# A change to a kernel

A Trainium2 kernel in raw Bass. Each change is traced through the code before it is run; then its result is given, and at the end why.

## The inputs

From the reference program:

~~~python
D_MODEL = 1024
BATCH = 1
SEQ = 512
DEPTH = 2
N_EVEN = (DEPTH + 1) // 2
N_ODD = DEPTH // 2
D_FF = 2816
POOL_WINDOWS = (2, 4, 8, 16)
POOL_GROUPS = len(POOL_WINDOWS)
POOL_DIM = D_MODEL // 2
POOL_GROUP_DIM = POOL_DIM // POOL_GROUPS
MLA_HEADS = 8
QK_NOPE_DIM = D_MODEL // 16
QK_ROPE_DIM = D_MODEL // 32
QK_HEAD_DIM = QK_NOPE_DIM + QK_ROPE_DIM
V_HEAD_DIM = D_MODEL // 16
Q_LORA_RANK = 3 * D_MODEL // 8
KV_LORA_RANK = D_MODEL // 4
ROPE_THETA = 10000.0
Q_BLOCK = 128
MIX_IN_EVEN = POOL_DIM + Q_LORA_RANK + KV_LORA_RANK + QK_ROPE_DIM
MIX_OUT_EVEN = POOL_DIM + MLA_HEADS * V_HEAD_DIM
CONV_DIM = D_MODEL
CONV_WIDTH = 3
NORM_EPS = 1e-6
DEPTH_2 = 1
MIX_WIDTH = D_MODEL
FNET_WIDTH = MIX_WIDTH // 2
FNET_GROUPS = 4
FNET_GROUP_DIM = FNET_WIDTH // FNET_GROUPS
HEAD_DIM = 64
N_Q_HEADS = (MIX_WIDTH - FNET_WIDTH) // HEAD_DIM
N_KV_HEADS = 2
GQA_GROUP = N_Q_HEADS // N_KV_HEADS
ATTN_WIDTH = N_Q_HEADS * HEAD_DIM
KV_WIDTH = N_KV_HEADS * HEAD_DIM
GRID_W = 64
def setup_inputs(seed=0):
    out = dict(first_inputs(seed))
    for name, value in second_inputs(seed + 1).items():
        if name != "x":
            out[name + "_2"] = value
    return out
def setup_inputs(seed=0):
    import zlib
    import numpy as np
    out = dict(_drawn_inputs(seed))
    spreads = {}
    factors = {'a_q_a_norm': 8.0,
     'a_kv_a_norm': 5.697,
     'a_q_head_norm': 8.0,
     'a_k_head_norm': 8.0,
     'ffn1_norm_2': 4.35,
     'mix_norm_2': 3.957,
     'fnet_b_2': 29.45,
     'q_norm_2': 8.0,
     'k_norm_2': 8.0,
     'ffn2_norm_2': 4.732}
    for name, (base, spread) in spreads.items():
        noise = np.random.default_rng([zlib.crc32(name.encode()), seed]).standard_normal(out[name].shape)
        drawn = base * np.exp(spread * noise) if base else spread * noise
        out[name] = __import__('jax').numpy.asarray(drawn.astype(out[name].dtype))
    for name, factor in factors.items():
        out[name] = (out[name] * factor).astype(out[name].dtype)
    return out
~~~

## The kernel

This version passes the check below. Parts that the changes do not touch are left out, as marked.

~~~python
import math
from contextlib import ExitStack
import numpy as np
import concourse.bass as bass
from concourse import mybir
from concourse.alu_op_type import AluOpType as ALU
F = mybir.dt.float32
R = mybir.dt.float32r
ACT = mybir.ActivationFunctionType
AX = mybir.AxisListType.X
T = 512
D = 1024
KT = D // 128
EPS = 1e-6
# ... lines 15 to 29 left out
class Queue:
    def __init__(self, sem):
        self.sem, self.count, self.items = sem, 0, []
    def __call__(self, fn, *waits, inc=True):
        self.items.append((fn, [w for w in flat(waits)], inc))
# ... lines 35 to 38 left out
    def play(self, eng):
        seen = {}
        for fn, waits, inc in self.items:
            for sem, value in waits:
# ... lines 43 to 48 left out
def flat(waits):
    for w in waits:
# ... lines 51 to 56 left out
class Ring:
# ... lines 58 to 61 left out
    def take(self):
        i = self.next % len(self.items)
        self.next += 1
        assert not self.held[i], "its last user is not yet named"
        self.held[i] = True
        waits, self.tokens[i] = self.tokens[i], []
        return i, self.items[i], waits
    def free(self, i, *tokens):
        self.held[i] = False
        self.tokens[i] += list(tokens)
def build(nc, a, out):
    with ExitStack() as ctx:
# ... lines 74 to 81 left out
        X = sb("X", [128, KT, T], F)
        Xh = sb("Xh", [128, KT, T], R)
        Xl = sb("Xl", [128, KT, T], R)
# ... lines 85 to 91 left out
        half = sb("half", [128, 32], F)
        rb = Ring([sb(f"rb{i}", [128, T], F) for i in range(2)])
# ... lines 94 to 97 left out
        r4s = Ring([sb(f"r4{i}", [128, 4], F) for i in range(4)])
        banks = Ring([ctx.enter_context(nc.psum_tensor(f"bank{i}", [128, 512], F)) for i in range(8)])
# ... lines 100 to 102 left out
        ident = col("ident", 0, 128)
        t_par = (s_par, 16)
        sp(lambda e: e.dma_start(par[:, :], a["par"]).then_inc(s_par, 16), inc=False)
        for t in range(KT):
            sp(lambda e, t=t: e.dma_start(X[:, t, :], a["xT"][t * 128:(t + 1) * 128, :]).then_inc(s_x, 16), inc=False)
        t_x = (s_x, 16 * KT)
        t_ones = pool(lambda e: e.memset(ones[:, :], 1.0))
        t_half = pool(lambda e: e.memset(half[:, :], -0.5))
        t_identR = act(lambda e: e.activation(identR[:, :], ident, ACT.Copy), t_par)
        t_maskR = act(lambda e: e.activation(maskR[:, :], col("mask", 0, 128), ACT.Copy), t_par)
        def chunks(w, k0, k1, n0, n1, per=None):
            n = n1 - n0
            per = per or min(4, CAP // n)
            got = []
            for k in range(k0, k1, per * 128):
                top = min(k1, k + per * 128)
                full = (top - k) // 128
                parts = []
                if full:
                    parts.append((128, 0, full, w[k:k + full * 128, n0:n1].rearrange("(k p) n -> p k n", p=128)))
                if rest := (top - k) % 128:
                    src = w[k + full * 128:top, n0:n1].rearrange("(k p) n -> p k n", k=1)
                    parts.append((rest, full, 1, src))
                got.append((parts, n, full + (rest > 0)))
            return got
        def chunks_ffn(wg, wu, wd):
            f, got = wg.shape[1], []
            for n0 in range(0, f, 256):
                n1 = min(f, n0 + 256)
                got += chunks(wg, 0, D, n0, n1, 4) + chunks(wu, 0, D, n0, n1, 4)
            for n0 in range(0, D, 256):
                got += chunks(wd, 0, f, n0, n0 + 256)
            return got
# ... lines 136 to 143 stand in the diff
            stream += chunks(a["a_w_q_up"][0], 0, 384, n0, n1)
        stream += chunks(a["a_w_pool"][0].rearrange("g c d -> (g c) d"), 0, 512, 0, 128)
        for n0 in range(0, D, 256):
            stream += chunks(a["a_w_out"][0], 0, D, n0, n0 + 256)
        for w in ("ffn2", "ffn1"):
            l = 0 if w == "ffn2" else 1
            stream += chunks_ffn(a[w + "_w_gate"][l], a[w + "_w_up"][l], a[w + "_w_down"][l])
        for m in range(KT):
            for part in (1, 2, 0):
                n0 = part * D + m * 128
                stream += chunks(a["c_w_in"][0], 0, D, n0, n0 + 128, 8)
        for n0 in range(0, D, 256):
            stream += chunks(a["c_w_out"][0], 0, D, n0, n0 + 256)
        stream += chunks_ffn(a["ffn2_w_gate"][1], a["ffn2_w_up"][1], a["ffn2_w_down"][1])
        stream += chunks_ffn(a["ffn1_w_gate_2"], a["ffn1_w_up_2"], a["ffn1_w_down_2"])
        for n0 in (1024, 512, 768, 0, 256):
            stream += chunks(a["w_in_2"], 0, D, n0, n0 + 256, 4)
        stream += chunks(a["dft_c"], 0, 128, 0, 256)
        stream += chunks(a["dft_cs"], 0, T, 0, T)
        stream += chunks(a["dft_ss"], 0, T, 0, T)
        stream += chunks(a["fnet_w_2"].rearrange("g c d -> (g c) d"), 0, 512, 0, 128)
        for n0 in range(0, D, 256):
# ... lines 166 to 172 left out
        def fetch():
# ... lines 174 to 179 left out
            waits, raw_used[r] = raw_used[r], []
            for rows, k0, nk, src in parts:
                dst = raw[r][0:rows, k0 * width:(k0 + nk) * width].rearrange("p (k n) -> p k n", n=width)
                sp(lambda e, dst=dst, src=src, r=r: e.dma_start(dst, src).then_inc(s_raw[r], 16), waits, inc=False)
                raw_fill[r] += 16
            landed[n] = (s_raw[r], raw_fill[r])
        def split():
# ... lines 187 to 194 left out
            for rows, k0, nk, _ in parts:
                sl = slice(k0 * width, (k0 + nk) * width)
                src, hi, lo = raw[r][0:rows, sl], wh[s][0:rows, sl], wl[s][0:rows, sl]
                th = act(lambda e, hi=hi, src=src: e.activation(hi, src, ACT.Copy), landed[n], freed)
                tl = dve(lambda e, hi=hi, lo=lo, src=src: e.tensor_tensor(lo, src, hi.bitcast(F), ALU.subtract),
                         th, landed[n], freed)
                tokens += [th, tl]
# ... lines 202 to 204 left out
        def use_chunk():
            n = pos["use"]
            pos["use"] += 1
            while pos["split"] <= min(n + AHEAD, len(stream) - 1):
                split()
            _, width, nk = stream[n]
            s = n % N_SPLIT
            h = wh[s][:, :].rearrange("p (k n) -> p k n", n=width) if CAP % width == 0 else \
                wh[s][:, 0:nk * width].rearrange("p (k n) -> p k n", n=width)
            l = wl[s][:, :].rearrange("p (k n) -> p k n", n=width) if CAP % width == 0 else \
                wl[s][:, 0:nk * width].rearrange("p (k n) -> p k n", n=width)
            return h, l, nk, ready.pop(n)
# ... lines 217 to 224 stand in the diff
        x_used = []
        def square_into(src, n, cell, *waits):
            p = src.shape[0]
            if n == 0:
                i, buf, w = acc.take()
                tok = act(lambda e: e.activation(buf[0:p, :], src, ACT.Square), *waits, w)
                return (i, buf, tok)
            i, buf, prev = cell
            j, s, w = sq.take()
            t1 = act(lambda e: e.activation(s[0:p, :], src, ACT.Square), *waits, w)
            t2 = dve(lambda e: e.tensor_tensor(buf[:, :], buf[:, :], s[:, :], ALU.add), t1, prev)
            sq.free(j, t2)
            return (i, buf, t2)
        def x_ready(t, tok, gain):
            xs["tok"][t] = tok
            if gain is not None:
                g = col(gain, t)
                th = act(lambda e: e.activation(Xh[:, t, :], X[:, t, :], ACT.Copy, scale=g), tok, x_used, t_par)
                tl = dve(lambda e: e.scalar_tensor_tensor(Xl[:, t, :], X[:, t, :], g, Xh[:, t, :].bitcast(F),
# ... lines 244 to 246 left out
        def token_stats(cells, n):
            b, bank, w = banks.take()
            got = []
            for c, (i, buf, tok) in enumerate(cells):
                for t in range(4):
                    tp = pe(lambda e, c=c, t=t, buf=buf: e.matmul(
                        bank[:, 4 * c + t:4 * c + t + 1], buf[:, t * 128:(t + 1) * 128], ones[:, 0:1],
                        start=True, stop=True), w, tok, t_ones)
                acc.free(i, tp)
            for c in range(len(cells)):
                k, v, wv = small.take()
                t1 = dve(lambda e, c=c, v=v: e.tensor_scalar(v[:, 0:4], bank[:, 4 * c:4 * c + 4], 1.0 / n[c], EPS,
                                                             ALU.mult, ALU.add), tp, wv)
                banks.free(b, t1)
                m, r4, wr = r4s.take()
                t2 = pool(lambda e, v=v, r4=r4: e.tensor_tensor(r4[:, :], v[:, 0:4], half[:, 0:4], ALU.pow),
                          t1, t_half, wr)
                small.free(k, t2)
                got.append((m, r4, t2))
            return got
        norm = {}
# ... lines 268 to 289 left out
        def proj(widths, kt, hook=None, hi=None, lo=None, dep=None, tail=128):
            hi, lo, dep = hi or Xh, lo or Xl, dep or (lambda k: x_split[k])
            held = [banks.take() for _ in widths]
            k, toks = 0, []
            first = True
            while k < kt:
                h, l, nk, tok = use_chunk()
                for kk in range(nk):
                    p = tail if k + kk == kt - 1 else 128
                    for m, wd in enumerate(widths):
                        b, bank, w = held[m]
                        sl = slice(m * 128, m * 128 + wd)
                        last = k + kk == kt - 1
                        tp = mm3(bank[0:wd, :], h[0:p, kk, sl], l[0:p, kk, sl], hi[0:p, k + kk, :], lo[0:p, k + kk, :],
                                 first, last, w, tok, dep(k + kk), inc=last or (kk == nk - 1 and m == len(widths) - 1))
                        if last:
                            toks.append(tp)
                    first = False
                chunk_done(tp)
                k += nk
                if hook:
                    hook()
            return [(b, bank, tp) for (b, bank, _), tp in zip(held, toks)], tp
# ... lines 313 to 320 left out
        def residual(hi, lo, kt, dep, factor, gain, tail=128):
# ... lines 322 to 339 left out
        def ffn(f, gain_next):
            nt = -(-f // 128)
            tail = f - (nt - 1) * 128
            with ExitStack() as scope:
                old = fence()
                Hh = sb(f"Hh{pos['use']}", [128, nt, T], R, scope)
                Hl = sb(f"Hl{pos['use']}", [128, nt, T], R, scope)
                tmp = Ring([sb(f"ft{pos['use']}_{i}", [128, T], F, scope) for i in range(3)], old)
                hdep = [None] * nt
                hook = hooks(None, stats_a, stats_b)
                for n0 in range(0, f, 256):
# ... lines 351 to 354 left out
                    for m, wd in enumerate(widths):
# ... lines 356 to 367 left out
                        t4 = dve(lambda e, A=A, B=B, wd=wd: e.tensor_tensor(A[0:wd, :], A[0:wd, :], B[0:wd, :],
                                                                           ALU.mult), t2, t3)
                        tmp.free(j, t4)
                        t5 = act(lambda e, A=A, ht=ht, wd=wd: e.activation(Hh[0:wd, ht, :], A[0:wd, :], ACT.Copy),
                                 t4, old)
                        t6 = dve(lambda e, A=A, ht=ht, wd=wd: e.tensor_tensor(
                            Hl[0:wd, ht, :], A[0:wd, :], Hh[0:wd, ht, :].bitcast(F), ALU.subtract), t5, t4, old)
                        tmp.free(i, t6)
                        hdep[ht] = [t5, t6]
                end_norm()
                x_used[:] = [last]
                residual(Hh, Hl, nt, lambda k: hdep[k], 0.5, gain_next, tail)
        def split_tile(hi, lo, src, scale, *waits, func=None):
            th = act(lambda e: e.activation(hi, src, ACT.Copy, scale=scale), *waits)
            tl = dve(lambda e: e.scalar_tensor_tensor(lo, src, scale, hi.bitcast(F), ALU.mult, ALU.subtract),
                     th, *waits)
            return [th, tl]
        def split_plain(hi, lo, src, *waits):
            th = act(lambda e: e.activation(hi, src, ACT.Copy), *waits)
            tl = dve(lambda e: e.tensor_tensor(lo, src, hi.bitcast(F), ALU.subtract), th, *waits)
# ... lines 388 to 400 stand in the diff
                q = slice(i * 128, i * 128 + 128)
                tp = mm3(bank[:, 0:n], QTh[:, q], QTl[:, q], KTh[:, 0:n], KTl[:, 0:n], True, not causal, w, deps,
                         inc=True)
                if causal:
                    tp = pe(lambda e: e.matmul(bank[:, n - 128:n], identR[:, :], maskR[:, :], start=False, stop=True),
                            t_identR, t_maskR)
                if i == 3:
# ... lines 408 to 423 stand in the diff
                for c in range(n // 128):
# ... lines 425 to 436 stand in the diff
                for j in range(4):
                    q0 = 128 * j if causal else 0
                    vh, vl, tv = V(j)
# ... lines 440 to 459 stand in the diff
                def s(name, shape, dt):
                    return sb("a_" + name, shape, dt, scope)
                RB = s("RB", [128, 10, T], R)
                QT = Ring([s(f"QT{i}", [128, 2, T], R) for i in range(2)], old)
                KTr = Ring([s(f"KT{i}", [128, 2, T], R) for i in range(2)], old)
                Vh = s("Vh", [128, 4, T], R)
                Vl = s("Vl", [128, 4, T], R)
                qtm = s("qtm", [128, 4, 8, 96], F)
                ktm = s("ktm", [128, 4, 8, 96], F)
                Pr = Ring([s(f"P{i}", [128, T], F) for i in range(3)], old)
                zf = Ring([s(f"zf{i}", [128, T], F) for i in range(2)], old)
                krT = s("krT", [32, T], F)
                up, T1, T2 = (s(n, [128, 528], F) for n in ("up", "T1", "T2"))
                krm = s("krm", [128, 4, 32], F)
                krr = s("krr", [128, 4, 32], F)
                krs = s("krs", [128, 4, 32], F)
                tabs = s("tabs", [128, 4, 4, 32], F)
                gcol = s("gcol", [128, 1], F)
# ... lines 478 to 484 left out
                for n, g in ((0, "gq"), (2, "gk")):
# ... lines 486 to 490 left out
                    t_tab.append(dve(lambda e, n=n, g2=g2: e.tensor_tensor(tabs[:, n + 1, :, 0:16], sin[:, :, 0:16], g2,
                                                                          ALU.mult), t_par, old))
                    t_tab.append(dve(lambda e, n=n, g1=g1: e.tensor_tensor(tabs[:, n + 1, :, 16:32], sin[:, :, 16:32],
                                                                          g1, ALU.mult), t_par, old))
                t_gc = dve(lambda e: e.tensor_tensor(gcol[:, :], col("kqcol", 0), col("kqcol", 1), ALU.mult), t_par, old)
                t_zero = [pool(lambda e, b=b: e.memset(b[:, 0:16], 0.0), old) for b in (up, T1, T2)]
                hook = hooks(None, stats_a, stats_b)
                lat = [None] * 5
                cells = [None, None]
                lath = [RB[:, i, :] for i in range(5)]
                latl = [RB[:, 5 + i, :] for i in range(5)]
                def latent(n, b, bank, tok):
                    _, r, tr = norm["rb"]
                    i, z, w = zf.take()
                    t1 = dve(lambda e: e.tensor_tensor(z[:, :], bank[:, :], r[:, :], ALU.mult), tok, tr, w)
                    banks.free(b, t1)
                    norm["uses"].append(t1)
                    g = col("qa", n) if n < 3 else col("kva", n - 3)
                    lat[n] = split_tile(lath[n], latl[n], z[:, :], g, t1, old, t_par)
# ... lines 510 to 525 stand in the diff
                    prev = pooled[g - 1][1] if g else t_zero
                    tu = dve(lambda e: e.tensor_tensor(up[:, 16:], bank[:, :], r[:, :], ALU.mult), tok, tr, prev, old)
                    banks.free(b, tu)
                    norm["uses"].append(tu)
                    src, dst, ts = up, T1, tu
                    for k in range(g + 1):
                        o = 1 << k
                        ts = dve(lambda e, src=src, dst=dst, o=o: e.tensor_tensor(
                            dst[:, 16:], src[:, 16:], src[:, 16 - o:528 - o], ALU.add), ts, prev, t_zero)
                        src, dst = dst, (T2 if dst is T1 else T1)
                    inv = col("inv", 16 * g, 16)
                    t1 = dve(lambda e: e.tensor_tensor(dst[:, 16:32], src[:, 16:32], inv, ALU.mult), ts, t_par)
                    t2 = dve(lambda e: e.tensor_tensor(dst[:, 16:32], dst[:, 16:32], up[:, 16:32], ALU.subtract), t1)
                    t3 = dve(lambda e: e.scalar_tensor_tensor(dst[:, 32:], src[:, 32:], 1.0 / (2 << g), up[:, 32:],
                                                              ALU.mult, ALU.subtract), ts)
                    ring = (QT, KTr)[g % 2]
                    i, buf, w = ring.take()
                    th = split_plain(buf[:, 0, :], buf[:, 1, :], dst[:, 16:], t2, t3, w)
                    pooled[g] = (ring, th, i, buf)
                def token_major(c, t, kt, k0, h, l, w, tok, n):
                    b, bank, wb = banks.take()
                    for k in range(kt):
                        sl = slice(t * 128, t * 128 + 128)
# ... lines 549 to 562 stand in the diff
                for t in range(4):
                    tp = pe(lambda e, t=t: e.transpose(bank[:, 32 * t:32 * t + 32], krT[:, 128 * t:128 * t + 128],
                                                       ident[0:32, 0:32]), w, t_kr, t_par)
                t1 = act(lambda e: e.activation(krm[:, :, :], bank[:, 0:128].rearrange("p (t c) -> p t c", t=4),
                                                ACT.Copy), tp, old)
                banks.free(b, t1)
                t2 = act(lambda e: e.activation(krs[:, :, :], krm[:, :, :], ACT.Square), t1, old)
                t_ssr = dve(lambda e: e.tensor_reduce(ssr[:, :], krs[:, :, :], AX, ALU.add), t2, old)
                def rotate(dst, src, tc, ts, shape, *waits):
                    i, A, wa = ra.take()
                    j, B, wb = rbb.take()
                    n = shape[1]
                    A, B = A[:, 0:n, :], B[:, 0:n, :]
                    u1 = dve(lambda e: e.tensor_tensor(A, src, tc, ALU.mult), *waits, wa)
                    u2 = dve(lambda e: e.tensor_tensor(B[:, :, 0:16], src[:, :, 16:32], ts[:, :, 0:16], ALU.mult),
                             *waits, wb)
                    u3 = dve(lambda e: e.tensor_tensor(B[:, :, 16:32], src[:, :, 0:16], ts[:, :, 16:32], ALU.mult),
                             *waits, wb)
                    u4 = dve(lambda e: e.tensor_tensor(dst, A, B, ALU.add), u1, u2, u3, *waits)
# ... lines 582 to 584 left out
                t_krr = rotate(krr[:, :, :], krm[:, :, :], tabs[:, 2], tabs[:, 3], [128, 4, 32], t1, t_tab, old)[1]
                vdep, kdep = [[] for _ in range(4)], [[] for _ in range(4)]
                for c in range(2):
                    h, l, _, tok = use_chunk()
                    hs = slice(4 * c, 4 * c + 4)
                    for t in range(4):
# ... lines 591 to 599 left out
                        u3 = dve(lambda e, t=t, s4=s4, hs=hs: e.tensor_reduce(ssk[:, t, hs], s4, AX, ALU.add), u2, old)
                        sq.free(i, u3)
                        vs = slice(256 * c, 256 * c + 256)
                        hi = Vh[:, t, vs].rearrange("p (h c) -> p h c", h=4)
                        lo = Vl[:, t, vs].rearrange("p (h c) -> p h c", h=4)
                        tv = split_tile(hi, lo, v4[:, :, 64:128], r1, tp, tk, old)
                        banks.free(b, u1, u2, *tv)
                        vdep[t] += tv
                        kdep[t] += [u1, u3]
                    chunk_done(tp)
                    w1 = dve(lambda e, hs=hs: e.tensor_tensor(vk[:, :, hs], ssk[:, :, hs],
                                                              bc(ssr[:, :], 2, [128, 4, 4]), ALU.add),
                             *kdep, t_ssr, old)
                    w2 = dve(lambda e, hs=hs: e.tensor_scalar(vk[:, :, hs], vk[:, :, hs], 1.0 / 96, EPS, ALU.mult,
                                                              ALU.add), w1)
                    w3 = pool(lambda e, hs=hs: e.tensor_tensor(rk[:, :, hs], vk[:, :, hs], half[:, 0:16].rearrange(
                        "p (a b) -> p a b", a=4), ALU.pow), w2, t_half, old)
                    kdep[c] = list(kdep[c]) + [w3]
                    if c == 0:
# ... lines 619 to 624 stand in the diff
                    hs = slice(h0, h0 + nh)
                    for t in range(4):
                        b, bank, tp = token_major(0, t, 3, 0, h, l, None, tok, nh * 96)
                        q4 = bank[:, 0:nh * 96].rearrange("p (h c) -> p h c", c=96)
                        u1 = act(lambda e, t=t, q4=q4, hs=hs: e.activation(qtm[:, t, hs, 0:64], q4[:, :, 0:64],
                                                                          ACT.Copy), tp, old)
                        i, sb_, w = sq.take()
                        s4 = sb_[:, 0:nh * 96].rearrange("p (h c) -> p h c", c=96)
                        u2 = act(lambda e, q4=q4, s4=s4: e.activation(s4, q4, ACT.Square), tp, w)
                        u3 = dve(lambda e, t=t, s4=s4, hs=hs: e.tensor_reduce(ssq[:, t, hs], s4, AX, ALU.add), u2, old)
                        sq.free(i, u3)
                        shape = [128, nh, 32]
                        tc, ts = bc(tabs[:, 0, t, :], 1, shape), bc(tabs[:, 1, t, :], 1, shape)
                        u4 = rotate(qtm[:, t, hs, 64:96], q4[:, :, 64:96], tc, ts, shape, u2, t_tab, old)
# ... lines 639 to 663 stand in the diff
                    ring, ths, i, buf = pooled[g]
                    b, bank, w = banks.take()
                    tp = mm3(bank[:, :], h[:, g, :], l[:, g, :], buf[:, 0, :], buf[:, 1, :], True, True, w, tok, ths,
                             inc=True)
                    ring.free(i, tp)
# ... lines 669 to 702 stand in the diff
            toks, last = [], None
            for mp in range(4):
                got, last = proj([128, 128], KT, dep=dep)
                for m, (b, bank, tok) in enumerate(got):
                    t = 2 * mp + m
                    tx = dve(lambda e, bank=bank, t=t: e.tensor_tensor(X[:, t, :], bank[:, :], X[:, t, :], ALU.add),
                             tok, xs["tok"][t], xs["busy"][t])
                    banks.free(b, tx)
                    toks.append(tx)
                    xs["acc"] = square_into(X[:, t, :], t, xs["acc"], tx)
                    xs["tok"][t] = tx
            x_used[:] = [last]
            for t in range(KT):
                g = col(gain_next, t)
                x_split[t] = split_tile(Xh[:, t, :], Xl[:, t, :], X[:, t, :], g, toks[t], x_used, t_par)
# ... lines 718 to 764 left out
        def mixer_fnet_gqa(gain_next):
            with ExitStack() as scope:
# ... lines 767 to 769 left out
                RB = s("RB", [128, 8, T], R)
# ... lines 771 to 795 left out
                def rotate(dst, src, tc, ts, n, *waits):
                    i, A, wa = ra.take()
                    j, B, wb = rbb.take()
                    A = A[:, 0:n * 64].rearrange("p (h c) -> p h c", c=64)
                    B = B[:, 0:n * 64].rearrange("p (h c) -> p h c", c=64)
                    u1 = dve(lambda e: e.tensor_tensor(A, src, tc, ALU.mult), *waits, wa)
                    us = []
                    for o in (0, 16, 32, 48):
                        p = o ^ 16
                        us.append(dve(lambda e, o=o, p=p: e.tensor_tensor(
                            B[:, :, o:o + 16], src[:, :, p:p + 16], ts[:, :, o:o + 16], ALU.mult), *waits, wb))
                    u4 = dve(lambda e: e.tensor_tensor(dst, A, B, ALU.add), u1, *us, *waits)
# ... lines 808 to 812 left out
                for blk in range(3):
# ... lines 814 to 866 left out
                    if blk == 0:
                        w1 = dve(lambda e: e.tensor_scalar(vk[:, :, :], ssk[:, :, :], 1.0 / 64, EPS, ALU.mult, ALU.add),
                                 *kdep, old)
                        w2 = pool(lambda e: e.tensor_tensor(rk[:, :, :], vk[:, :, :], half[:, 0:8].rearrange(
# ... lines 871 to 960 left out
                for g in range(4):
                    b, bank, w = banks.take()
                    tp = mm3(bank[:, :], h[:, g, :], l[:, g, :], RB[:, g, :], RB[:, 4 + g, :], True, True, w, tok,
                             mdep[g], inc=True)
                    bias = col("fb", g)
                    th = act(lambda e, g=g, bank=bank, bias=bias: e.activation(Xh[:, g, :], bank[:, :], ACT.Identity,
                                                                              bias=bias), tp, x_used, t_par)
                    tl = dve(lambda e, g=g, bank=bank, bias=bias: e.scalar_tensor_tensor(
                        Xl[:, g, :], bank[:, :], bias, Xh[:, g, :].bitcast(F), ALU.add, ALU.subtract),
                        th, tp, x_used, t_par)
                    ccdep[g] = [th, tl]
                    banks.free(b, th, tl)
                chunk_done(tp)
                def head(h):
                    def make():
                        p, off, kv = h // 2, 64 * (h % 2), h // 4
                        rows = slice(off, off + 64)
                        def V(j):
                            return (V2h[:, j, kv].rearrange("p a b -> p (a b)"),
                                    V2l[:, j, kv].rearrange("p a b -> p (a b)"), vdep[j])
                        return (QTs[rows, 0, p, :], QTs[rows, 1, p, :], KTs[rows, 0, kv, :], KTs[rows, 1, kv, :], V,
# ... lines 982 to 988 stand in the diff
            fetch()
        for t in range(KT):
            x_ready_late(t, t_x, "ffn1_0")
        ffn(2816, "mix_0")
        mixer_pool_mla("ffn2_0")
        ffn(2816, "ffn1_1")
        ffn(2816, "mix_1")
        mixer_conv("ffn2_1")
        ffn(2816, "ffn1_2")
        ffn(2752, "mix_2")
# ... lines 999 to 1002 left out
        _, r, tr = norm["rb"]
        with ExitStack() as scope:
            old = fence()
            fin = [sb(f"fin{t}", [128, T], F, scope) for t in range(KT)]
            for t in range(KT):
                tf = dve(lambda e, t=t: e.scalar_tensor_tensor(fin[t][:, :], X[:, t, :], col("final", t), r[:, :],
# ... lines 1009 to 1014 left out
        def _(e):
            sp.play(e)
            e.wait_ge(s_out, 16 * KT)
# ... lines 1018 to 1041 left out
    cc, sc = angles((pos % 64).astype(f), 32)
# ... lines 1043 to 1097 left out
~~~

## The check

Each version is built for the chip and then run in the instruction-level simulator with its race detector on. The run must end, and the outputs must be finite and agree with the reference within bounds. A version can fail by a data race, a semaphore race, a deadlock, NaN or inf, wrong values, a read of memory that it has not written, or a refusal by the build. The simulator fills memory that was never written with NaN and refuses most reads of bytes that still belong to an earlier tile.

## Change 1, to the kernel above

~~~diff
--- before.py
+++ after.py
@@ -136,8 +136,8 @@
         stream = []
         stream += chunks_ffn(a["ffn1_w_gate"][0], a["ffn1_w_up"][0], a["ffn1_w_down"][0])
         wi = a["a_w_in"][0]
-        for n0, n1 in ((512, 768), (768, 1024), (1024, 1184), (0, 256), (256, 512)):
-            stream += chunks(wi, 0, D, n0, n1, 4)
+        for n0, n1 in ((0, 256), (256, 512), (896, 1024), (1024, 1184), (512, 768), (768, 896)):
+            stream += chunks(wi, 0, D, n0, n1, 8 if n1 - n0 == 128 else 4)
         for n0 in (0, 512):
             stream += chunks(a["a_w_kv_up"][0], 0, 256, n0, n0 + 512)
         for n0, n1 in ((0, 288), (288, 576), (576, 768)):
@@ -217,8 +217,8 @@
         def chunk_done(token):
             split_used[(pos["use"] - 1) % N_SPLIT].append(token)
         def mm3(o, lh, ll, rh, rl, start, stop, *waits, inc=False, skip=False):
-            pe(lambda e: e.matmul(o, lh, rl, start=start, stop=False, skip_group_check=skip), *waits, inc=False)
-            pe(lambda e: e.matmul(o, ll, rh, start=False, stop=False, skip_group_check=skip), inc=False)
+            pe(lambda e: e.matmul(o, ll, rh, start=start, stop=False, skip_group_check=skip), *waits, inc=False)
+            pe(lambda e: e.matmul(o, lh, rl, start=False, stop=False, skip_group_check=skip), inc=False)
             return pe(lambda e: e.matmul(o, lh, rh, start=False, stop=stop, skip_group_check=skip), inc=inc)
         xs = {"tok": [None] * KT, "acc": None, "gain": None}
         x_split = [None] * KT
@@ -388,13 +388,13 @@
             return [th, tl]
         def bc(ap, axis, shape):
             return ap.unsqueeze(axis).to_broadcast(shape)
-        def attention(heads, causal, PT, Pr, mx, sc, t_sc, nb, L, Li, cc, ccdep, old):
+        def attention(heads, causal, PT, Pr, mx, sc, nb, L, Li, cc, ccdep, old, prep=None):
             PTh, PTl = PT
             pt_free = [list(old) for _ in range(4)]
             state = {}
             def scores(h, i):
                 if i == 0:
-                    state[h] = {"ops": heads[h](), "p": []}
+                    state[h] = {"ops": heads[h](), "p": [], "pt": []}
                 QTh, QTl, KTh, KTl, V, off, deps, done = state[h]["ops"]
                 n = 128 * (i + 1) if causal else T
                 b, bank, w = banks.take()
@@ -408,16 +408,20 @@
                     done(tp)
                 c = 4 * h + i
                 t1 = dve(lambda e: e.tensor_reduce(mx[:, c:c + 1], bank[:, 0:n], AX, ALU.max), tp, old)
-                s1 = sc(i, h)
+                s1, ts = sc(i, h)
                 t2 = dve(lambda e: e.scalar_tensor_tensor(nb[:, c:c + 1], mx[:, c:c + 1], -1.0, s1, ALU.mult,
-                                                          ALU.mult), t1, t_sc, old)
+                                                          ALU.mult), t1, ts, old)
                 j, P, wp = Pr.take()
                 t3 = act(lambda e: e.activation(P[:, 0:n], bank[:, 0:n], ACT.Exp, bias=nb[:, c:c + 1], scale=s1,
-                                                accum_out=L[:, c:c + 1]), t2, t_sc, wp, old)
+                                                accum_out=L[:, c:c + 1]), t2, ts, wp, old)
                 banks.free(b, t3)
+                state[h]["p"].append([j, P, n, t3])
+            def normalise(h, i):
+                p = state[h]["p"][i]
+                _, P, n, t3 = p
+                c = 4 * h + i
                 t4 = dve(lambda e: e.reciprocal(Li[:, c:c + 1], L[:, c:c + 1]), t3, old)
-                t5 = dve(lambda e: e.tensor_scalar(P[:, 0:n], P[:, 0:n], Li[:, c:c + 1], None, ALU.mult), t4, t3)
-                state[h]["p"].append((j, P, n, t5))
+                p[3] = dve(lambda e: e.tensor_scalar(P[:, 0:n], P[:, 0:n], Li[:, c:c + 1], None, ALU.mult), t4, t3)
             def turn(h, i):
                 j, P, n, tok = state[h]["p"][i]
                 b, bank, w = banks.take()
@@ -425,12 +429,18 @@
                     tp = pe(lambda e, c=c: e.transpose(bank[:, c * 128:(c + 1) * 128], P[:, c * 128:(c + 1) * 128],
                                                        ident), w, tok, t_par)
                 Pr.free(j, tp)
+                return b, bank, n, tp
+            def turned_high(h, i, b, bank, n, tp):
+                dh = PTh[:, 0:n // 128, i * 128:(i + 1) * 128]
+                src = bank[:, 0:n].rearrange("p (c q) -> p c q", q=128)
+                return act(lambda e: e.activation(dh, src, ACT.Copy), tp, pt_free)
+            def turned_low(h, i, b, bank, n, tp, th):
                 dh = PTh[:, 0:n // 128, i * 128:(i + 1) * 128]
                 dl = PTl[:, 0:n // 128, i * 128:(i + 1) * 128]
                 src = bank[:, 0:n].rearrange("p (c q) -> p c q", q=128)
-                ts = split_plain(dh, dl, src, tp, pt_free)
-                banks.free(b, *ts)
-                state[h].setdefault("pt", []).extend(ts)
+                tl = dve(lambda e: e.tensor_tensor(dl, src, dh.bitcast(F), ALU.subtract), th, tp, pt_free)
+                banks.free(b, th, tl)
+                state[h]["pt"] += [th, tl]
             def out(h):
                 QTh, QTl, KTh, KTl, V, off, deps, done = state[h]["ops"]
                 b, bank, w = banks.take()
@@ -440,20 +450,37 @@
                     tp = mm3(bank[:, q0:T], vh, vl, PTh[:, j, q0:T], PTl[:, j, q0:T], j == 0, j == 3, w, tv,
                              state[h]["pt"], inc=True)
                     pt_free[j] = [tp]
+                return b, bank, off, tp
+            def put(h, b, bank, off, tp):
                 rows = slice(off, off + 64)
                 t = 4 + h // 2
                 ts = split_plain(cc[0][rows, t, :], cc[1][rows, t, :], bank[rows, :], tp, x_used)
                 banks.free(b, *ts)
                 ccdep[t] += ts
             n, ahead = 4 * len(heads), len(Pr.items)
+            if prep:
+                prep(0)
+                prep(1)
             for k in range(ahead):
                 scores(*divmod(k, 4))
-            for k in range(n):
-                turn(*divmod(k, 4))
-                if k % 4 == 3:
-                    out(k // 4)
+                normalise(*divmod(k, 4))
+            for k in range(n + 1):
+                h, i = divmod(k, 4)
+                b = turn(h, i) if k < n else None
+                o = None
+                if i == 0 and k:
+                    o = out(h - 1)
+                th = turned_high(h, i, *b) if b else None
                 if k + ahead < n:
                     scores(*divmod(k + ahead, 4))
+                if prep and i == 1 and h + 2 < len(heads):
+                    prep(h + 2)
+                if b:
+                    turned_low(h, i, *b, th)
+                if 0 < k and k + ahead - 1 < n and k + ahead - 1 >= ahead:
+                    normalise(*divmod(k + ahead - 1, 4))
+                if o:
+                    put(h - 1, *o)
         def mixer_pool_mla(gain_next):
             with ExitStack() as scope:
                 old = fence()
@@ -510,16 +537,6 @@
                     c = int(n >= 3)
                     cells[c] = square_into(z[:, :], n if n < 3 else n - 3, cells[c], t1)
                     zf.free(i, *lat[n], (act.sem, act.count))
-                got = proj([128, 128], KT, hook=hook)[0] + proj([128, 128], KT, hook=hook)[0]
-                for n in range(4):
-                    latent(n, *got[n])
-                got, _ = proj([128, 32], KT)
-                latent(4, *got[0])
-                b, bank, tok = got[1]
-                _, r, tr = norm["rb"]
-                t_kr = dve(lambda e, bank=bank, r=r: e.tensor_tensor(krT[:, :], bank[0:32, :], r[0:32, :], ALU.mult), tok, tr, old)
-                banks.free(b, t_kr)
-                norm["uses"].append(t_kr)
                 pooled = [None] * 4
                 def pool_group(g, b, bank, tok):
                     _, r, tr = norm["rb"]
@@ -549,14 +566,25 @@
                         tp = mm3(bank[:, 0:n], lath[k0 + k][:, sl], latl[k0 + k][:, sl], h[:, k, 0:n], l[:, k, 0:n],
                                  k == 0, k == kt - 1, wb, tok, lat[k0 + k], inc=k == kt - 1)
                     return b, bank, tp
+                got = proj([128, 128], KT, hook=hook)[0] + proj([128, 128], KT, hook=hook)[0]
+                for g in range(4):
+                    pool_group(g, *got[g])
+                got, _ = proj([128], KT)
+                latent(3, *got[0])
+                got, _ = proj([128, 32], KT)
+                latent(4, *got[0])
+                b, bank, tok = got[1]
+                _, r, tr = norm["rb"]
+                t_kr = dve(lambda e, bank=bank, r=r: e.tensor_tensor(krT[:, :], bank[0:32, :], r[0:32, :], ALU.mult),
+                           tok, tr, old)
+                banks.free(b, t_kr)
+                norm["uses"].append(t_kr)
                 got, _ = proj([128, 128], KT)
-                for g in range(2):
-                    pool_group(g, *got[g])
-                got, last = proj([128, 128], KT)
-                st = token_stats(cells, [384, 256])
-                (mq, r4q, tq), (mk, r4k, tk) = st
-                for g in range(2, 4):
-                    pool_group(g, *got[g - 2])
+                [(mk, r4k, tk)] = token_stats(cells[1:], [256])
+                for n in range(2):
+                    latent(n, *got[n])
+                got, last = proj([128], KT)
+                latent(2, *got[0])
                 x_used[:] = [last]
                 end_norm()
                 b, bank, w = banks.take()
@@ -619,6 +647,22 @@
                         rk0 = w3
                 rk1 = w3
                 r4s.free(mk, rk1, *vdep)
+                def finish_keys():
+                    kfin = []
+                    for t in range(4):
+                        rkb = bc(rk[:, t, :], 2, [128, 8, 64])
+                        x1 = dve(lambda e, t=t, rkb=rkb: e.tensor_tensor(ktm[:, t, :, 0:64], ktm[:, t, :, 0:64], rkb,
+                                                                        ALU.mult), kdep, rk0, rk1)
+                        x2 = dve(lambda e, t=t: e.tensor_tensor(ktm[:, t, :, 64:96], bc(krr[:, t, :], 1, [128, 8, 32]),
+                                                                bc(rk[:, t, :], 2, [128, 8, 32]), ALU.mult),
+                                 t_krr, rk0, rk1, old)
+                        kfin += [x1, x2]
+                    return kfin
+                [(mq, r4q, tq)] = token_stats(cells[:1], [384])
+                y1 = dve(lambda e: e.tensor_tensor(r2q[:, :], r4q[:, :], r4q[:, :], ALU.mult), tq, old)
+                y5 = dve(lambda e: e.tensor_scalar(r1q[:, :], r4q[:, :], 96 ** -0.5, None, ALU.mult), tq, old)
+                r4s.free(mq, y1, y5)
+                t_sc, sc_later = {}, []
                 qdep = [[] for _ in range(4)]
                 for h0, nh in ((0, 3), (3, 3), (6, 2)):
                     h, l, _, tok = use_chunk()
@@ -639,25 +683,22 @@
                         banks.free(b, u1, u2, *u4)
                         qdep[t] += [u1, u3, u4[1]]
                     chunk_done(tp)
-                kfin = []
-                for t in range(4):
-                    rkb = bc(rk[:, t, :], 2, [128, 8, 64])
-                    x1 = dve(lambda e, t=t, rkb=rkb: e.tensor_tensor(ktm[:, t, :, 0:64], ktm[:, t, :, 0:64], rkb,
-                                                                    ALU.mult), kdep, rk0, rk1)
-                    x2 = dve(lambda e, t=t: e.tensor_tensor(ktm[:, t, :, 64:96], bc(krr[:, t, :], 1, [128, 8, 32]),
-                                                            bc(rk[:, t, :], 2, [128, 8, 32]), ALU.mult),
-                             t_krr, rk0, rk1, old)
-                    kfin += [x1, x2]
-                y1 = dve(lambda e: e.tensor_tensor(r2q[:, :], r4q[:, :], r4q[:, :], ALU.mult), tq, old)
-                y2 = dve(lambda e: e.tensor_tensor(vq[:, :, :], ssq[:, :, :], bc(r2q[:, :], 2, [128, 4, 8]), ALU.mult),
-                         y1, qdep, old)
-                y3 = dve(lambda e: e.tensor_scalar(vq[:, :, :], vq[:, :, :], 1.0 / 96, EPS, ALU.mult, ALU.add), y2)
-                y4 = pool(lambda e: e.tensor_tensor(rq[:, :, :], vq[:, :, :], half[:, :].rearrange(
-                    "p (a b) -> p a b", a=4), ALU.pow), y3, t_half, old)
-                y5 = dve(lambda e: e.tensor_scalar(r1q[:, :], r4q[:, :], 96 ** -0.5, None, ALU.mult), tq, old)
-                t_sc = dve(lambda e: e.tensor_tensor(sc[:, :, :], rq[:, :, :], bc(r1q[:, :], 2, [128, 4, 8]), ALU.mult),
-                           y4, y5, old)
-                r4s.free(mq, y1, y5)
+                    if h0 == 0:
+                        kfin = finish_keys()
+                    hn = slice(0, 4 * nh)
+                    y2 = dve(lambda e, hs=hs, nh=nh: e.tensor_tensor(vq[:, :, hs], ssq[:, :, hs],
+                                                                    bc(r2q[:, :], 2, [128, 4, nh]), ALU.mult),
+                             y1, qdep, old)
+                    y3 = dve(lambda e, hs=hs: e.tensor_scalar(vq[:, :, hs], vq[:, :, hs], 1.0 / 96, EPS, ALU.mult,
+                                                              ALU.add), y2)
+                    y4 = pool(lambda e, hs=hs, hn=hn: e.tensor_tensor(rq[:, :, hs], vq[:, :, hs], half[:, hn].rearrange(
+                        "p (a b) -> p a b", a=4), ALU.pow), y3, t_half, old)
+                    sc_later.append((hs, nh, y4))
+                for hs, nh, y4 in sc_later:
+                    ts = dve(lambda e, hs=hs, nh=nh: e.tensor_tensor(sc[:, :, hs], rq[:, :, hs],
+                                                                    bc(r1q[:, :], 2, [128, 4, nh]), ALU.mult), y4, y5, old)
+                    for h in range(hs.start, hs.stop):
+                        t_sc[h] = ts
                 ccdep = [[] for _ in range(KT)]
                 h, l, _, tok = use_chunk()
                 for g in range(4):
@@ -669,34 +710,35 @@
                     ccdep[g] = split_tile(Xh[:, g, :], Xl[:, g, :], bank[:, :], col("pscale", g), tp, x_used, t_par)
                     banks.free(b, *ccdep[g])
                 chunk_done(tp)
+                made = {}
                 def head(h):
-                    def make():
-                        res = []
-                        for ring, tm, dep, gain in ((QT, qtm, qdep, None), (KTr, ktm, kfin, gcol)):
-                            b, bank, w = banks.take()
-                            for t in range(4):
-                                tp = pe(lambda e, t=t, tm=tm, bank=bank: e.transpose(bank[0:96, t * 128:(t + 1) * 128],
-                                                                         tm[:, t, h, :], ident), w, dep, t_par)
-                            i, buf, wr = ring.take()
-                            hi, lo = buf[0:96, 0, :], buf[0:96, 1, :]
-                            if gain is None:
-                                ts = split_plain(hi, lo, bank[0:96, :], tp, wr)
-                            else:
-                                ts = split_tile(hi, lo, bank[0:96, :], gain[0:96, 0:1], tp, wr, t_gc)
-                            banks.free(b, *ts)
-                            res.append((ring, i, hi, lo, ts))
-                        (rq_, iq, qh, ql, tq_), (rk_, ik, kh, kl, tk_) = res
-                        def done(tok):
-                            rq_.free(iq, tok)
-                            rk_.free(ik, tok)
-                        def V(j):
-                            vs = slice(128 * (h // 2), 128 * (h // 2) + 128)
-                            return Vh[:, j, vs], Vl[:, j, vs], vdep[j]
-                        return qh, ql, kh, kl, V, 64 * (h % 2), [tq_, tk_], done
-                    return make
+                    return lambda: made[h]
+                def prep(h):
+                    res = []
+                    for ring, tm, dep, gain in ((QT, qtm, qdep, None), (KTr, ktm, kfin, gcol)):
+                        b, bank, w = banks.take()
+                        for t in range(4):
+                            tp = pe(lambda e, t=t, tm=tm, bank=bank: e.transpose(bank[0:96, t * 128:(t + 1) * 128],
+                                                                     tm[:, t, h, :], ident), w, dep, t_par)
+                        i, buf, wr = ring.take()
+                        hi, lo = buf[0:96, 0, :], buf[0:96, 1, :]
+                        if gain is None:
+                            ts = split_plain(hi, lo, bank[0:96, :], tp, wr)
+                        else:
+                            ts = split_tile(hi, lo, bank[0:96, :], gain[0:96, 0:1], tp, wr, t_gc)
+                        banks.free(b, *ts)
+                        res.append((ring, i, hi, lo, ts))
+                    (rq_, iq, qh, ql, tq_), (rk_, ik, kh, kl, tk_) = res
+                    def done(tok):
+                        rq_.free(iq, tok)
+                        rk_.free(ik, tok)
+                    def V(j):
+                        vs = slice(128 * (h // 2), 128 * (h // 2) + 128)
+                        return Vh[:, j, vs], Vl[:, j, vs], vdep[j]
+                    made[h] = (qh, ql, kh, kl, V, 64 * (h % 2), [tq_, tk_], done)
                 lat_used = [(pe.sem, pe.count)]
                 attention([head(h) for h in range(8)], True, (RB[:, 0:4, :], RB[:, 4:8, :]), Pr, mx,
-                          lambda i, h: sc[:, i, h:h + 1], t_sc, nb, L, Li, (Xh, Xl), ccdep, old + lat_used)
+                          lambda i, h: (sc[:, i, h:h + 1], t_sc[h]), nb, L, Li, (Xh, Xl), ccdep, old + lat_used, prep)
                 dep = lambda k: ccdep[k]
                 mixer_out(dep, gain_next)
         def mixer_out(dep, gain_next):
@@ -982,7 +1024,7 @@
                                 off, [qt_dep[p], kt_dep[kv]], lambda tok: None)
                     return make
                 attention([head(h) for h in range(8)], False, (RB[:, 0:4, :], RB[:, 4:8, :]), Pr, mx,
-                          lambda i, h: sc[:, i, h:h + 1], t_sc, nb, L, Li, (Xh, Xl), ccdep,
+                          lambda i, h: (sc[:, i, h:h + 1], t_sc), nb, L, Li, (Xh, Xl), ccdep,
                           old + [(pe.sem, pe.count)])
                 mixer_out(lambda k: ccdep[k], gain_next)
         for _ in range(N_RAW):
~~~

### Trace

1. Hunks in order.
 - Stream: `w_in` columns reordered to (0,256), (256,512), (896,1024), (1024,1184), (512,768), (768,896), with `per` 8 at width 128.
 - `mm3`: the first two partial products are swapped.
 - `attention`: `t_sc` comes from `sc(i, h)`, and `prep` is added. `scores`/`normalise`, `turn`/`turned_high`/`turned_low` and `out`/`put` are split, with a new loop.
 - Mixer: pool groups go first, then latents 3, 4, 0, 1, 2. One `token_stats` call becomes two, the second placed after the kv loop.
 - `finish_keys` runs once, in the first head group's pass; y2 to y4 and `sc` run per head group.
 - `head` becomes a lookup in `made`, filled by `prep`. The GQA lambda returns a pair.

2. Do weights and projections still match? Pool is columns 0 to 511, q is 512 to 895, kv is 896 to 1151 and rope is 1152 to 1183. Two `proj([128, 128])` give pool 0 to 3. `proj([128])` on 896 gives latent 3. `[128, 32]` on 1024 gives latent 4 and rope. `[128, 128]` on 512 gives latents 0 and 1, and `[128]` on 768 gives latent 2. Chunk counts are 2+2+1+2+2+1 = 10, and 10 before. Width 128 with 8 k-tiles is already a `c_w_in` shape. The hook still gets four calls. This matches.

3. `mm3`: the first matmul keeps `start=start` and all the waits, and the dependency lists hold both high and low tokens. The sum is the same up to rounding.

4. Do the cells hold? `latent(3)` calls `square_into(..., 0, ...)` and takes an `acc` slot; `latent(4)` adds to it. `token_stats(cells[1:], [256])` frees it. `latent(0)` takes another slot, kept until `token_stats(cells[:1], [384])`. At most one is held by this pair, against two before. `x_used[:] = [last]` names the final X projection, and `end_norm()` follows `latent(2)`.

5. Attention loop, with ahead = 3 and n = 32. The prologue scores and normalises items 0, 1 and 2. At k=0: turn 0, scores 3 (head 0, i=3, so `done` frees QT and KTr), and no normalise. At k=1: turn 1, scores 4, `prep(2)` into the slots head 0 freed, normalise 3. At k=4: turn 4, `out(0)` sets `pt_free`, then `turned_high` waits on it; scores 7, normalise 6, `put(0)`. At k=29: normalise 31. At k=32: only `out(7)` and `put`. Item 3 is normalised at k=1 and turned at k=3. No slot is taken while held. Banks held at once stay at four or fewer, and `turned_low` waits `th`, so ACT and DVE do not share the bank at once.

6. Per-group scales: `half[:, 0:12]` viewed as [128,4,3] fits the slice; for nh=2 it is 8 columns. `t_sc[h]` is filled for 0 to 7. `finish_keys` runs after `rk0` and `rk1` exist. The loop `for h in range(hs.start, hs.stop)` rebinds `h`, but `use_chunk()` rebinds it again, and `prep` has its own parameter.

7. Rebinding raises the question of closures. `Queue.__call__` does `self.items.append((fn, ...))`, and `play` goes through the items later, so a free variable is looked up at its final value. Which mixer lambdas have one that is rebound? The rope block: after `b, bank, w = banks.take()` comes `pe(lambda e, t=t: e.transpose(bank[:, 32 * t:32 * t + 32], ...), w, t_kr, t_par)` and `t1 = act(lambda e: e.activation(krm[:, :, :], bank[:, 0:128]...`. Neither binds `bank`. Later in the same scope `b, bank, tp = token_major(...)` rebinds it, and last `b, bank, w = banks.take()` in the pool loop does. Thus both really touch the bank of pool group g=3.

8. Count takes after the rope take, called number r. Before the change: the kv loop takes 2 x 4 = 8 (one `banks.free(b, ...)` per t; the taking line is left out), the q loop 3 x 4 = 12, the pool loop 4. The last is r+24, and 24 mod 8 = 0: the same physical bank, so waits and frees fitted. After the change, `token_stats(cells[:1], [384])` between the kv and q loops adds one `banks.take()`. The last is r+25, physical bank r+1. `prep` takes inside its own function and does not rebind the mixer's `bank`.

9. Who else uses physical bank r+1?
 - Earlier: take r-7. Backwards from r: r-1 is latent 2, r-2 is stats, r-3 and r-4 are latents 0 and 1, r-5 and r-6 are the [128,32] projection, r-7 is latent 3. Its reader, the DVE multiply of `latent(3)`, precedes `t_kr` on DVE, and the transposes wait `t_kr`. That side is ordered.
 - Later: take r+1 is the kv loop's first `token_major`, c=0, t=0. It writes bank r+1 after waiting `wb` (latent 3's DVE read), the weight token and `lat[3]`, `lat[4]`. The ACT copy `t1` into `krm` reads bank r+1 columns 0 to 127 after the transposes. Its token was given to `banks.free` for slot r, not r+1.

10. Could another wait order the kv matmul after `t1`? `lat[3]` and `lat[4]` are ACT and DVE tokens from before `t1`. The weight token is `ready.pop(n)`. `split()` runs ahead while `pos["split"] <= min(n + AHEAD, ...)`, so with AHEAD at least 1 that chunk was split during earlier projections, before `t1`. The value of AHEAD is in a left-out line; only 0 would put the split behind `t1` on ACT. PE program order places the matmuls right behind the transposes and gives ACT no protection. So the ACT read and the PE write overlap in one bank and quadrants with nothing ordering them. The Trainium skill's PSUM page says such a pair must be semaphore-guarded by bank × quadrant and that a collision raises an error.

11. Remaining places: deadlock is not seen, since every wait names an item queued earlier. The GQA pair `(sc[...], t_sc)` unpacks into `s1, ts`. If the matmul did land first, `krm` would also hold wrong values, but the unordered pair is met first.

12. Weighing: the rearranged attention, the scales and the weight order hold. The added bank take moves the late-bound `bank` of the rope transposes by one slot, so the `krm` copy is unordered with the first kv matmul. A data race in PSUM is forecast, with wrong values as its possible companion.

Verdict before the run: it fails with a data race (chance of passing: 6 in 100).

### Result

The version failed with a data race.

~~~text
PsumBankConflict: PSUM bank conflict (core 0): Activation READ(bank4) and the earlier PE WRITE(bank4) both use PSUM bank 4, partitions 0-31, and nothing orders them: the earlier instruction is PE instruction #1848 and engine Activation is only synchronized with PE instructions through #1842.
Prior Instruction I-3581 :  PE Matmult out=[dt.float32@bank4_set:[[512, 128], [1, 512]]] in=[dt.float32r@wh0_set+512:[[1024, 128], [1, 512]], dt.float32r@a_RB_set+2048:[[5120, 128], [1, 128]]] start_tensor_calc=False stop_tensor_calc=True tile_size=(128, 128) tile_position=(0, 0)  update:S[s_pe]++1
Current Instruction I-15757 : ACT Activation wait:S[s_pe]>=126 out=[dt.float32@a_krm_set:[[128, 128], [1, 128]]] in=[dt.float32@bank4_set:[[512, 128], [1, 128]], 0, 1, 0] func=ActivationFunctionType.Copy  update:S[s_act]++1
~~~

## Trying a fix

Steps 7 to 10 found this fault. PE #1848 closes the first kv `token_major`'s six matmuls, after the last rope transpose, #1842. The ACT copy into `krm` waits only through #1842, yet late-bound `bank` makes both use bank 4. Both rope lambdas need their own bank.

~~~diff
--- before.py
+++ after.py
@@ -590,7 +590,7 @@
                 b, bank, w = banks.take()
                 for t in range(4):
-                    tp = pe(lambda e, t=t: e.transpose(bank[:, 32 * t:32 * t + 32], krT[:, 128 * t:128 * t + 128],
+                    tp = pe(lambda e, t=t, bank=bank: e.transpose(bank[:, 32 * t:32 * t + 32], krT[:, 128 * t:128 * t + 128],
                                                        ident[0:32, 0:32]), w, t_kr, t_par)
-                t1 = act(lambda e: e.activation(krm[:, :, :], bank[:, 0:128].rearrange("p (t c) -> p t c", t=4),
+                t1 = act(lambda e, bank=bank: e.activation(krm[:, :, :], bank[:, 0:128].rearrange("p (t c) -> p t c", t=4),
                                                 ACT.Copy), tp, old)
                 banks.free(b, t1)
~~~

Both lambdas now keep the bank of their own `banks.take()`, so the waits in `w` and the token given to `banks.free(b, t1)` guard the slot that is touched. No take, wait or byte is added. The other printed mixer lambdas that name `bank` bind it or have it local to their function. The remaining risk is a second fault in the reordered attention or in a left-out line; the ring order recounts cleanly, so a pass is likely. Chance of passing: 88 in 100.

The patched version passed the check.

The pass confirms that keeping the rope block's own bank in both lambdas was enough: the recorded waits and the freed token now guard the bank that is used. It cures the fault, adds no wait and gives up no part of the change. The reordered projections, split scales and attention loop passed together, so no single hunk is proven alone. The patched version was not run on a chip.

## Why change 1 failed

A replayed lambda must use the ring slot whose waits were recorded with it. Before the change only the number of takes, a multiple of the ring length, protected the rope lines: the late name fell on the same physical bank by luck. A chip can be harmed: the Trainium skill's PSUM page says that a TensorE write and a ScalarE read on one bank and quadrant at the same time raise an error, and that colliding reads can return wrong data.

The trace in hindsight. Steps 7 to 10 decided it and hold. Step 8 leaned on left-out lines for the kv takes, and step 10 on the unseen `AHEAD`; the message bears out their conclusion, since it finds nothing that orders the two instructions. The wrong values named in step 11 would come from the same late name and were not seen on their own; the patched version removes that cause.

To carry over. When builder lambdas are replayed later, check each free name that is rebound in the same scope. In a change that adds, moves or removes a ring take, recount the takes modulo the ring length between the recorded use and the last rebinding.
